# A change to a kernel

A Trainium2 kernel in Tile for eight cores. Each change is traced through the code before it is run; then its result is given, and at the end why.

## The inputs

From the reference program:

~~~python
D_MODEL = 2048
BATCH = 1
SEQ = 256
DEPTH = 1
MLA_HEADS = 8
MLA_Q_RANK = 512
MLA_KV_RANK = 256
MLA_NOPE_DIM = 128
MLA_ROPE_DIM = 64
MLA_V_DIM = 128
MLA_QK_DIM = MLA_NOPE_DIM + MLA_ROPE_DIM
MLA_Q_BLOCK = 128
MOBA_HEADS = 8
MOBA_HEAD_DIM = 128
MOBA_BLOCK = 256
MOBA_TOPK = 3
MOBA_Q_CHUNK = 32
MLA_WIDTH = MLA_HEADS * MLA_V_DIM
MOBA_WIDTH = MOBA_HEADS * MOBA_HEAD_DIM
MIX_WIDTH = MLA_WIDTH + MOBA_WIDTH
IN_SPLITS = (MLA_Q_RANK, MLA_KV_RANK, MLA_ROPE_DIM, MOBA_WIDTH, MOBA_WIDTH, MOBA_WIDTH)
IN_PROJ_DIM = sum(IN_SPLITS)
FFN_DIM = 5632
ROPE_THETA = 10000.0
NORM_EPS = 1e-6
NEG_INF = -1e30
kernel_name = "hymba_mla_moba_macaron_block"
_drawn_inputs = setup_float32
def setup_float32(seed: int = 0) -> dict:
    key = jax.random.key(0)
    ks = jax.random.split(key, 24)
    def w(k, fan_in, fan_out):
        return jax.random.normal(k, (DEPTH, fan_in, fan_out), jnp.float32) * fan_in ** -0.5
    def g(k, n):
        return 1.0 + 0.02 * jax.random.normal(k, (DEPTH, n), jnp.float32)
    return {
        "x": jax.random.normal(ks[0], (BATCH, SEQ, D_MODEL), jnp.float32),
        "ffn1_pre_g": g(ks[1], D_MODEL),
        "ffn1_w_gate": w(ks[2], D_MODEL, FFN_DIM),
        "ffn1_w_up": w(ks[3], D_MODEL, FFN_DIM),
        "ffn1_w_down": w(ks[4], FFN_DIM, D_MODEL),
        "ffn1_post_g": g(ks[5], D_MODEL),
        "mix_pre_g": g(ks[6], D_MODEL),
        "w_in": w(ks[7], D_MODEL, IN_PROJ_DIM),
        "mla_q_norm_g": g(ks[8], MLA_Q_RANK),
        "mla_kv_norm_g": g(ks[9], MLA_KV_RANK),
        "mla_w_uq": w(ks[10], MLA_Q_RANK, MLA_HEADS * MLA_QK_DIM),
        "mla_w_ukv": w(ks[11], MLA_KV_RANK, MLA_HEADS * (MLA_NOPE_DIM + MLA_V_DIM)),
        "mla_out_g": g(ks[12], MLA_WIDTH),
        "moba_out_g": g(ks[13], MOBA_WIDTH),
        "w_out": w(ks[14], MIX_WIDTH, D_MODEL),
        "mix_post_g": g(ks[15], D_MODEL),
        "ffn2_pre_g": g(ks[16], D_MODEL),
        "ffn2_w_gate": w(ks[17], D_MODEL, FFN_DIM),
        "ffn2_w_up": w(ks[18], D_MODEL, FFN_DIM),
        "ffn2_w_down": w(ks[19], FFN_DIM, D_MODEL),
        "ffn2_post_g": g(ks[20], D_MODEL),
    }
def setup_float32(seed=0):
    import zlib
    import numpy as np
    out = dict(_drawn_inputs(seed))
    spreads = {}
    factors = {'ffn1_pre_g': 3.056,
     'ffn1_post_g': 4.423,
     'mla_q_norm_g': 6.387,
     'mla_kv_norm_g': 4.056,
     'mla_out_g': 22.667,
     'moba_out_g': 21.73,
     'mix_post_g': 10.629,
     'ffn2_pre_g': 19.875,
     'ffn2_post_g': 35.069}
    for name, (base, spread) in spreads.items():
        noise = np.random.default_rng([zlib.crc32(name.encode()), seed]).standard_normal(out[name].shape)
        drawn = base * np.exp(spread * noise) if base else spread * noise
        out[name] = __import__('jax').numpy.asarray(drawn.astype(out[name].dtype))
    for name, factor in factors.items():
        out[name] = (out[name] * factor).astype(out[name].dtype)
    return out
def setup_inputs():
    return {k: jnp.asarray(v).astype(jnp.bfloat16) for k, v in setup_float32(0).items()}
~~~

## The kernel

This version passes the check below. Parts that the changes do not touch are left out, as marked.

~~~python
import contextlib
import heapq
import math
import numpy as np
import ml_dtypes
from concourse import mybir
import concourse.bass as bass
BF = mybir.dt.bfloat16
F16 = mybir.dt.float16
F32 = mybir.dt.float32
I32 = mybir.dt.int32
AF = mybir.ActivationFunctionType
# ... lines 13 to 15 left out
EPS = 1e-6
# ... lines 17 to 32 left out
def _consts():
    ident = np.eye(128, dtype=np.float32)
# ... lines 35 to 45 left out
    cb = np.concatenate([ident, rot, kst, mask, dup], axis=1).astype(ml_dtypes.bfloat16)
# ... lines 47 to 55 left out
    c2, s2 = tables(64)
    cf = np.concatenate([c1, s1, blk, m16, np.concatenate([c2, s2], axis=0)], axis=1)
    return cb, cf.astype(np.float32)
class _Sched:
    def __init__(self):
        self.free = {"P": 0.0, "V": 0.0, "A": 0.0}
        self.ev, self.blocked, self.heap, self.n = {}, {}, [], 0
    def spawn(self, gen, t, bias=0.0):
        heapq.heappush(self.heap, (t + bias, self.n, t, bias, gen))
        self.n += 1
    def signal(self, key, t):
        self.ev[key] = t
        for g, t0, bias in self.blocked.pop(key, []):
            self.spawn(g, max(t, t0), bias)
    def run(self):
        while self.heap:
            _, _, t, bias, g = heapq.heappop(self.heap)
            self.now = t
            while True:
                try:
                    k, v, *w = g.send(None)
                except StopIteration:
                    break
                if k == "S":
                    self.signal(v, t)
                    continue
                if k == "E":
                    if v in self.ev:
                        if self.ev[v] <= t:
                            continue
                        t = self.ev[v]
                    else:
                        self.blocked.setdefault(v, []).append((g, t, bias))
                        break
                elif k == "T":
                    t = max(t, v)
                elif k == "X":
                    t += v
                else:
                    s = max(t, self.free[k])
                    self.free[k] = s + v
                    t = s + v + (w[0] if w else 0.13)
                self.spawn(g, t, bias)
                break
        assert not self.blocked, list(self.blocked)
def kernel(tc, ins, outs):
    nc = tc.nc
    cb_np, cf_np = _consts()
    cb_d = nc.inline_tensor(cb_np, "c_bf")
    cf_d = nc.inline_tensor(cf_np, "c_f32")
    pid = nc.sync.partition_id()
    E = mybir.EngineType
    with contextlib.ExitStack() as st:
        st.enter_context(tc.manual_schedule(engines={E.PE, E.Activation, E.DVE, E.Pool, E.SP}))
        wp = st.enter_context(tc.sbuf_pool(name="w", bufs=1))
        ap = st.enter_context(tc.sbuf_pool(name="a", bufs=2))
        pp = st.enter_context(tc.psum_pool(name="ps", bufs=5))
        def big(h, name):
            return pp.tile([128, 512], F32, name=f"{name}_{h}", tag="big", bufs=4)
        def T(h, shape, dt, name, tag, bufs):
            return ap.tile(shape, dt, name=f"{name}_{h}", tag=f"{tag}_{h}", bufs=bufs)
        def misc(h, shape, dt, name):
            return pp.tile(shape, dt, name=f"{name}_{h}", tag=f"misc_{h}", bufs=2)
        chain = []
        def load(out, in_, ahead=6):
            i = nc.sync.dma_start(out=out, in_=in_)
            if len(chain) >= ahead:
                tc.add_manual_dep(
                    i.ins, chain[-ahead].ins.name,
                    mybir.DependencyInfo(mybir.DependencyClass.Sync, mybir.DependencyReason.DATA),
                    reason="dma throttle")
            chain.append(i)
            return i
# ... lines 129 to 131 left out
        YR = [wp.tile([128, 256], F16, name=f"YR_{h}") for h in range(2)]
        b16 = lambda t: t[:, 0:1024].bitcast(BF)
        h16 = lambda t: t[:, 0:1024].bitcast(F16)
# ... lines 135 to 137 left out
        HT = [S1[h][:].bitcast(F16).rearrange("p (r f) -> p r f", r=8) for h in range(2)]
        U1 = [h16(S2[h]).rearrange("p (r f) -> p r f", r=8) for h in range(2)]
        U2f = [S2[h][:].rearrange("p (r f) -> p r f", r=8) for h in range(2)]
        U2 = [S2[h][:].bitcast(F16).rearrange("p (t k) -> p t k", k=18) for h in range(2)]
        OG = [b16(S2[h]).rearrange("p (r f) -> p r f", r=8) for h in range(2)]
        cb = wp.tile([128, 640], BF, name="cb")
# ... lines 144 to 153 stand in the diff
                gs.append(wp.tile([128, 704], BF, name=f"g{n}_{k}", tag="wgu", bufs=37))
                us.append(wp.tile([128, 704], BF, name=f"u{n}_{k}", tag="wgu", bufs=37))
            for k in range(12):
                ds.append(dz[k // 6] if k % 6 == 5 else wp.tile([128, 1024], BF, name=f"d{n}_{k}", tag="wd", bufs=16))
            return gs, us, ds
        dz = [wp.tile([128, 1024], BF, name=f"dz{i}") for i in range(2)]
        for t in dz:
            nc.gpsimd.memset(t[64:128, :], 0.0)
        W1 = ffn_weights(1)
        W2 = ffn_weights(2)
        def load_gu(n, W, k, ahead=6):
# ... lines 165 to 167 left out
        def load_d(n, W, i, ahead=6):
# ... lines 169 to 192 left out
        for nm in ("ffn1_post_g", "mix_pre_g"):
# ... lines 194 to 211 left out
        for nm in ("mix_post_g", "ffn2_pre_g"):
# ... lines 213 to 217 left out
        for i in range(4):
            load(w_o[:, i * 4:(i + 1) * 4, :], ins["w_out"][0, i * 512:(i + 1) * 512, :].rearrange("(k p) f -> p k f", p=128), LATE)
# ... lines 220 to 224 left out
        S = _Sched()
        nc.scalar.preload_act_table_set("natural_log_exp_and_others")
        P = lambda d, l=0.2: ("P", d, l)
        V = lambda d, l=0.13: ("V", d, l)
        A = lambda d, l=0.13: ("A", d, l)
        X = lambda d: ("X", d)
# ... lines 231 to 238 stand in the diff
        dve.memset(ones[:], 1.0)
        ones_q = wp.tile([128, 1], BF, name="ones_q")
        dve.memset(ones_q[:], 1.0 / 512)
        ones_kv = wp.tile([128, 1], BF, name="ones_kv")
# ... lines 243 to 248 left out
        hb3 = [wp.tile([128, 256], BF, name=f"hb3_{h}") for h in range(2)]
        for h in range(2):
            dve.memset(hb3[h][:], 0.0)
        gT = wp.tile([128, 24], F32, name="gT")
        w_uqs = wp.tile([128, 4, 256], F16, name="w_uqs")
        w_ukvs = wp.tile([128, 2, 256], F16, name="w_ukvs")
        gh = {nm: wp.tile([128, 256], F32, name="gh_" + nm) for nm in ("ffn1_post_g", "ffn2_post_g", "G2")}
        kT_n = wp.tile([128, 256], F16, name="kT_n")
        kT_p = wp.tile([128, 256], F16, name="kT_p")
        v_a = wp.tile([128, 2, 128], F16, name="v_a")
        kT_m = wp.tile([128, 256], F16, name="kT_m")
        v_m = wp.tile([128, 2, 128], F16, name="v_m")
        X1 = [wp.tile([128, 256], F32, name=f"x1_{h}") for h in range(2)]
        X2 = [wp.tile([128, 256], F32, name=f"x2_{h}") for h in range(2)]
        X1G = [wp.tile([128, 256], F32, name=f"x1g_{h}") for h in range(2)]
# ... lines 264 to 269 stand in the diff
            lg = T(h, [128, 2], F32, "lg", "lg", 3)
            nc.scalar.activation(lg[:, 0:n], src, AF.Ln, bias=cvals[bias][:], scale=scale)
            yield A(0.17, 0.04)
            nc.scalar.activation(out, lg[:, 0:n], AF.Exp, scale=-0.5)
            for o, c, pw, f in outs:
                nc.scalar.activation(o, lg[:, c:c + 1], AF.Exp, scale=pw, bias=cvals[f][:] if f else 0.0)
            yield A(0.12 * (1 + len(outs)), 0.1)
        cc_box = []
        def send(h, key, out, in_, lat, **kw):
# ... lines 279 to 281 left out
            cc.wait_inc(sem, inc, acquire=[out])
            S.signal(("sent", key), S.now)
            return X(lat)
        def gu_mm(ps, lhs, W, c, k):
# ... lines 286 to 308 stand in the diff
                nc.scalar.activation(th, th, AF.Ln, bias=cvals["one"][:])
# ... lines 310 to 316 stand in the diff
            tp = misc(h, [128, 256], BF, "tp")
            nc.tensor.transpose(tp[:, 0:128], hb[:, 0:128], ident)
            nc.tensor.transpose(tp[:, 128:256], hb[:, 128:256], ident)
            yield P(0.14)
            dve.tensor_copy(hTt[h][:, 2 * c:2 * c + 2, :], tp[:].rearrange("p (k t) -> p k t", t=128))
            yield V(0.33)
            yield ("S", ("hT", n, h, c))
        def dn_evac(h, n, j, ps):
            if j % 2 == 0:
                nc.scalar.copy(part[h][:, j * 512:(j + 1) * 512], ps[:])
                yield A(0.48)
            else:
# ... lines 329 to 350 stand in the diff
                ps[j] = big(h, "dn")
                for k in range(4):
                    yield from part_mm(j, k)
            yield ("E", ("hT", n, h, 2))
            for j in range(3):
                for k in range(4, 6):
                    yield from part_mm(j, k)
# ... lines 358 to 378 stand in the diff
            nc.scalar.activation(jk[:, 1664:2048], x[:, 1664:2048], AF.Square, accum_out=ss[:, 2:3])
            S.free["A"] = max(S.free["A"], S.now) + 1.45
# ... lines 381 to 437 stand in the diff
            dve.tensor_scalar(gh["ffn1_post_g"][:], gvec["ffn1_post_g"][:], 0.5, None, ALU.mult)
            yield V(0.2)
            for h in range(2):
                j = T(h, [128, 256], F32, "junk", "junk", 1)
                ss = T(h, [128, 1], F32, "ss", "ss", 2)
                nc.scalar.activation(j[:], xr[h][:], AF.Square, accum_out=ss[:])
                yield A(0.4)
                ps = misc(h, [128, 1], F32, "ssp")
                mm(ps[:], lhsT=blk, rhs=ss[:], start=True, stop=True)
                yield P(0.1)
                yield from rsqrt(h, SC[h][:, 0:1], ps[:], bias="one", outs=[(SC[h][:, 1:2], 0, -1.0, "e256")])
            yield ("E", ("sent", "U10"))
            gps = misc(1, [128, 8], BF, "gps2")
            nc.tensor.transpose(gps[:], grow2[:], ident[0:8, 0:8])
            yield P(0.1)
            dve.tensor_copy(gT[:, 16:24], gps[:])
            yield V(0.1)
            for i in range(4):
                dve.tensor_scalar(w_uqs[:, i, 0:192], w_uq[:, i, :], gT[:, 16 + i:17 + i], None, ALU.mult)
                yield V(0.18, 0.0)
            dve.tensor_scalar(w_uqs[:, :, 192:224], w_uqs[:, :, 160:192], -1.0, None, ALU.mult)
            dve.tensor_copy(w_uqs[:, :, 224:256], w_uqs[:, :, 128:160])
            yield V(0.2, 0.0)
            for i in range(2):
                dve.tensor_scalar(w_ukvs[:, i, :], w_ukv[:, i, :], gT[:, 20 + i:21 + i], None, ALU.mult)
                yield V(0.2, 0.0)
            yield ("T", 65.0)
            dve.tensor_scalar(gh["ffn2_post_g"][:], gvec["ffn2_post_g"][:], 0.5, None, ALU.mult)
            yield V(0.2)
            dve.tensor_tensor(gh["G2"][:], gvec["mix_post_g"][:], gvec["ffn2_pre_g"][:], ALU.mult)
            yield V(0.3)
        def stats(h, src):
            j = T(h, [128, 256], F32, "junk", "junk", 1)
            ss = T(h, [128, 1], F32, "ss", "ss", 2)
# ... lines 472 to 488 left out
        def shard_to_cols(h, u, us):
            tp = misc(h, [128, 256], F16, "utp")
# ... lines 491 to 495 left out
        def middle(h):
            rs = yield from reduce_parts(h, 1)
            hg = T(h, [128, 256], F32, "hg", "hg", 2)
            g = stats(h, rs[:])
            yield next(g)
            dve.tensor_tensor(hg[:], rs[:], gh["ffn1_post_g"][:], ALU.mult)
            r = yield from g
            x1 = X1[h]
            dve.scalar_tensor_tensor(x1[:], hg[:], r[:], xr[h][:], ALU.mult, ALU.add)
            yield V(0.4)
            g = stats(h, x1[:])
            yield next(g)
            xg = T(h, [128, 256], F32, "hg", "hg", 2)
            dve.tensor_tensor(xg[:], x1[:], gvec["mix_pre_g"][:], ALU.mult)
            r = yield from g
            u = T(h, [128, 256], F16, "u", "u", 1)
            dve.tensor_scalar(u[:], xg[:], r[:], None, ALU.mult)
            yield V(0.25)
            us = T(h, [128, 256], F16, "us", "us", 1)
            yield from shard_to_cols(h, u[:], us[:].rearrange("p (a k) -> p a k", k=16))
            yield send(h, f"U1{h}", U1[h], us[:], 3.4, repeat="R p f -> S p R f")
            S.spawn(moba(h), S.now + 1.2, 0.3 * h)
            dve.scalar_tensor_tensor(X1G[h][:], x1[:], SC[h][:, 0:1], gvec["ffn2_pre_g"][:], ALU.mult, ALU.mult)
            yield from mla(h)
            yield from project(h)
            yield from second_norm(h)
# ... lines 522 to 525 left out
        def softmax_pv(h, ps, scale, v, col, gcol, tg):
            nk = 128 * (h + 1)
            snd = send32[h][:].bitcast(F16)
            mx = T(h, [128, 1], F32, "mx", "mx" + tg, 1)
            dve.reduce_max(mx[:], ps[:, 0:nk], axis=mybir.AxisListType.X)
            yield V(0.2 + 0.13 * h)
            nm = T(h, [128, 1], F32, "nm", "nm" + tg, 1)
            dve.tensor_scalar(nm[:], mx[:], scale, -1.0, ALU.mult, ALU.mult)
            yield V(0.07)
            p = T(h, [128, 256], F16, "p", "p" + tg, 1)
            rs = T(h, [128, 1], F32, "rs", "rs" + tg, 1)
            nc.scalar.activation(p[:, 0:nk], ps[:, 0:nk], AF.Exp, bias=nm[:], scale=scale, accum_out=rs[:])
            yield A(0.3 + 0.13 * h)
            ri = T(h, [128, 1], F32, "ri", "ri" + tg, 1)
            dve.reciprocal(ri[:], rs[:])
            yield V(0.07)
            dgi = T(h, [128, 128], F16, "dgi", "dgi" + tg, 1)
            dve.tensor_scalar(dgi[:], ident16[:], ri[:], None, ALU.mult)
            yield V(0.15)
            tp = misc(h, [128, 256], F32, "ptp")
            for b in range(h + 1):
                mm(tp[:, b * 128:(b + 1) * 128], lhsT=p[:, b * 128:(b + 1) * 128], rhs=dgi[:], start=True, stop=True)
            yield P(0.07 * (h + 1))
            pT = T(h, [128, 256], F16, "pT", "pT" + tg, 1)
            dve.tensor_copy(pT[:, 0:nk], tp[:, 0:nk])
            yield V(0.2 + 0.13 * h)
            o = misc(h, [128, 128], F32, "o")
            for b in range(h + 1):
                mm(o[:], lhsT=v[:, b, :], rhs=pT[:, b * 128:(b + 1) * 128], start=(b == 0), stop=(b == h))
            yield P(0.07 * (h + 1))
            sq = T(h, [128, 128], BF, "sq", "sq" + tg, 1)
            nc.scalar.activation(sq[:], o[:], AF.Square)
            dve.tensor_scalar(snd[:, col * 128:(col + 1) * 128], o[:], gT[:, gcol:gcol + 1], None, ALU.mult)
            yield V(0.2)
            s2 = misc(h, [128, 1], F32, "s2")
            mm(s2[:], lhsT=sq[:], rhs=ones[:], start=True, stop=True)
            yield P(0.07)
            dve.tensor_copy(send32[h][:, 128 + col:129 + col], s2[:])
            yield V(0.07)
            yield ("S", ("head", h, col))
        def moba(h):
            ts = slice(h * 128, (h + 1) * 128)
            u = u1(h)
            yield ("E", ("lat", h))
            qk = big(h, "qk")
            for i, w in enumerate((w_q, w_k)):
                for k in range(16):
                    mm(qk[:, i * 128:(i + 1) * 128], lhsT=w[:, k, :], rhs=u(k), start=(k == 0), stop=(k == 15))
                    if k % 4 == 3:
                        yield P(0.34, 0.0)
            yield X(0.15)
            qb = T(h, [128, 256], F16, "qb", "qb", 1)
            nc.scalar.copy(qb[:], qk[:, 0:256])
            yield A(0.27)
            mm(qk[:, 256:512], lhsT=rot, rhs=qb[:], start=True, stop=True)
            yield P(0.13)
            t1 = T(h, [128, 2, 128], F16, "t1", "t1", 1)
            t2 = T(h, [128, 2, 128], F16, "t2", "t2", 1)
            nc.gpsimd.tensor_tensor(t1[:], qb[:].rearrange("p (i t) -> p i t", i=2), cosT[:, ts].unsqueeze(1).to_broadcast([128, 2, 128]), ALU.mult)
            dve.tensor_tensor(t2[:], qk[:, 256:512].rearrange("p (i t) -> p i t", i=2), sinT[:, ts].unsqueeze(1).to_broadcast([128, 2, 128]), ALU.mult)
            yield V(0.35)
            yield X(0.4)
            dve.tensor_tensor(kT_m[:, ts], t1[:, 1, :], t2[:, 1, :], ALU.add)
            yield V(0.15)
            vp = misc(h, [128, 128], F32, "vp")
            for k in range(16):
                mm(vp[:], lhsT=u(k), rhs=w_v[:, k, :], start=(k == 0), stop=(k == 15))
                if k % 4 == 3:
                    yield P(0.34, 0.0)
            yield X(0.15)
            nc.scalar.copy(v_m[:, h, :], vp[:])
            yield A(0.2)
            sm = big(h, "sm")
            if h:
                for i, t in enumerate((t1, t2)):
                    mm(sm[:, 0:128], lhsT=t[:, 0, :], rhs=kT_m[:, 0:128], start=(i == 0), stop=(i == 1))
            for i, t in enumerate((t1, t2)):
                mm(sm[:, ts], lhsT=t[:, 0, :], rhs=kT_m[:, ts], start=(i == 0), stop=False)
            mm(sm[:, ts], lhsT=ident, rhs=mask, start=False, stop=True)
            yield P(0.25 + 0.14 * h)
            yield from softmax_pv(h, sm, 128 ** -0.5, v_m, 1, 23, "m")
        def mla(h):
            ts = slice(h * 128, (h + 1) * 128)
            u = u1(h)
            lp = misc(h, [128, 128], F32, "lp")
            for k in range(16):
                mm(lp[:], lhsT=w_lat[:, k, :], rhs=u(k), start=(k == 0), stop=(k == 15))
            yield P(1.4)
            yield ("S", ("lat", h))
            ls = T(h, [128, 128], F16, "ls", "ls", 1)
            nc.scalar.copy(ls[:], lp[:])
            yield A(0.2)
            C = CT[h]
            yield send(h, f"CT{h}", C[:], ls[:], 3.1, repeat="R p f -> S p R f")
            sq = T(h, [128, 6, 128], BF, "csq", "csq", 1)
            nc.scalar.activation(sq[:, 4:6, :], C[:, 4:6, :], AF.Square)
            nc.scalar.activation(sq[:, 0:4, :], C[:, 0:4, :], AF.Square)
            pr = big(h, "pr")
            kp, qp = pr[:, 0:256], pr[:, 256:384]
            for i in range(2):
                mm(kp, lhsT=C[:, 4 + i, :], rhs=w_ukvs[:, i, :], start=(i == 0), stop=(i == 1))
            yield P(0.26)
            st_ = misc(h, [128, 2], F32, "st")
            for i in range(2):
                mm(st_[:, 0:1], lhsT=sq[:, 4 + i, :], rhs=ones_kv[:], start=(i == 0), stop=(i == 1))
            kr = T(h, [128, 128], F16, "kr", "kr", 1)
            nc.scalar.copy(kr[:], kp[:, 0:128])
            yield P(0.1)
            pe = big(h, "pe")
            for i in range(4):
                mm(pe[:, 0:128], lhsT=w_uqs[:, i, 128:256], rhs=C[:, i, :], start=(i == 0), stop=(i == 3))
            mm(pe[:, 128:256], lhsT=kst, rhs=C[:, 6, :], start=True, stop=True)
            for i in range(4):
                mm(qp, lhsT=w_uqs[:, i, 0:128], rhs=C[:, i, :], start=(i == 0), stop=(i == 3))
            for i in range(4):
                mm(st_[:, 1:2], lhsT=sq[:, i, :], rhs=ones_q[:], start=(i == 0), stop=(i == 3))
            rb = T(h, [128, 2], F32, "rb", "rb", 1)
            sc = T(h, [128, 1], F32, "sc", "scq", 1)
            yield from rsqrt(h, rb[:], st_[:], outs=[(sc[:], 1, -0.5, "s192")])
            dgk = T(h, [128, 128], F16, "dgk", "dgk", 1)
            dve.tensor_scalar(dgk[:], ident16[:], rb[:, 0:1], None, ALU.mult)
            yield V(0.15)
            mm(pe[:, 256:384], lhsT=kr[:], rhs=dgk[:], start=True, stop=True)
            tq = T(h, [128, 2, 128], F16, "tq", "tq", 1)
            dve.tensor_tensor(tq[:], pe[:, 0:256].rearrange("p (i t) -> p i t", i=2), cmT[:, ts].unsqueeze(1).to_broadcast([128, 2, 128]), ALU.mult)
            qn = T(h, [128, 128], F16, "qn", "qn", 1)
            nc.scalar.copy(qn[:], qp)
            yield V(0.35)
            mm(pe[:, 384:512], lhsT=dup, rhs=tq[:, 1, :], start=True, stop=True)
            nc.scalar.copy(kT_n[:, ts], pe[:, 256:384])
            yield P(0.07)
            nc.scalar.copy(kT_p[:, ts], pe[:, 384:512])
            nc.scalar.activation(v_a[:, h, :], kp[:, 128:256], AF.Copy, scale=rb[:, 0:1])
            yield A(0.2)
            sa = big(h, "sa")
            if h:
                mm(sa[:, 0:128], lhsT=qn[:], rhs=kT_n[:, 0:128], start=True, stop=False)
                mm(sa[:, 0:128], lhsT=tq[:, 0, :], rhs=kT_p[:, 0:128], start=False, stop=True)
            mm(sa[:, ts], lhsT=ident, rhs=mask, start=True, stop=False)
            mm(sa[:, ts], lhsT=qn[:], rhs=kT_n[:, ts], start=False, stop=False)
            mm(sa[:, ts], lhsT=tq[:, 0, :], rhs=kT_p[:, ts], start=False, stop=True)
            yield P(0.25 + 0.14 * h)
            yield from softmax_pv(h, sa, sc[:], v_a, 0, 22, "a")
        def project(h):
            yield ("E", ("head", h, 0))
            yield ("E", ("head", h, 1))
            yield send(h, f"HT{h}", HT32[h], send32[h][:], 3.3, repeat="R p f -> S p R f")
            yp = big(h, "yp")
            rr = T(h, [128, 2], F32, "rr2", "rr2", 1)
            dve.reduce_sum(rr[:], HT32[h][:, :, 128:130].rearrange("p r c -> p c r"), axis=mybir.AxisListType.X)
            for r in range(8):
                mm(yp[:, 256:512], lhsT=HT[h][:, r, 128:256], rhs=w_o[:, 8 + r, :], start=(r == 0), stop=(r == 7))
            yield P(0.2, 0.05)
            yield from rsqrt(h, rr[:], rr[:], 1.0 / 1024)
            yield P(1.1, 0.0)
            for r in range(8):
                mm(yp[:, 0:256], lhsT=HT[h][:, r, 0:128], rhs=w_o[:, r, :], start=(r == 0), stop=(r == 7))
            yield P(0.7, 0.0)
            yt = T(h, [128, 256], F32, "yt", "hg", 2)
            nc.scalar.activation(yt[:], yp[:, 256:512], AF.Copy, scale=rr[:, 1:2])
            yield P(0.6)
            y = T(h, [128, 256], F16, "y", "u", 1)
            dve.scalar_tensor_tensor(y[:], yp[:, 0:256], rr[:, 0:1], yt[:], ALU.mult, ALU.add)
            yield V(0.4)
            yield send(h, f"YR{h}", YR[h][:], y[:], 2.2, rearrange="R (S a) f -> S (a R) f")
        def second_norm(h):
            yr = YR[h]
            yg = T(h, [128, 256], F32, "yg", "hg", 2)
            ygs = T(h, [128, 256], F32, "ygs", "hg", 2)
            g = stats(h, yr[:])
            yield next(g)
            dve.scalar_tensor_tensor(ygs[:], yr[:], SC[h][:, 0:1], gh["G2"][:], ALU.mult, ALU.mult)
            nc.gpsimd.tensor_tensor(yg[:], yr[:], gvec["mix_post_g"][:], ALU.mult)
            r = yield from g
            u = T(h, [128, 256], F16, "u", "u", 1)
            dve.scalar_tensor_tensor(u[:], ygs[:], r[:], X1G[h][:], ALU.mult, ALU.add)
            yield V(0.4, 0.0)
            dve.scalar_tensor_tensor(X2[h][:], yg[:], r[:], X1[h][:], ALU.mult, ALU.add)
            us = us2[h]
            j = T(h, [128, 256], F32, "junk", "junk", 1)
            ss = T(h, [128, 1], F32, "ss", "ss", 2)
# ... lines 707 to 710 left out
            yield send(h, f"U2{h}", U2f[h], us[:], 3.4, repeat="R p f -> S p R f")
            yield ("S", ("U2", h))
            M = T(h, [128, 8, 16], F32, "M", "M", 1)
            dve.tensor_tensor(M[:], U2f[h][:, :, 8].unsqueeze(2).to_broadcast([128, 8, 16]), m16.unsqueeze(1).to_broadcast([128, 8, 16]), ALU.mult)
            yield V(0.3)
            yield X(0.4)
            ps = misc(h, [128, 1], F32, "r2p")
            mm(ps[:], lhsT=M[:].rearrange("p r a -> p (r a)"), rhs=ones_d[:], start=True, stop=True)
            yield P(0.1)
            lg = T(h, [128, 2], F32, "lg", "lg", 3)
            nc.scalar.activation(lg[:, 0:1], ps[:], AF.Ln)
            yield A(0.15, 0.04)
# ... lines 723 to 729 stand in the diff
            yield ("E", ("U2", 0))
            for c in range(3):
                yield from gu(0, 2, c, u2(0), W2, R2[0])
            yield from dn(0, 2, W2)
            yield ("E", ("U2", 1))
            for c in range(3):
                yield from gu(1, 2, c, u2(1), W2, R2[1])
            yield from dn(1, 2, W2)
        def final(h):
            rs = yield from reduce_parts(h, 2)
            hg = T(h, [128, 256], F32, "hg", "hg", 2)
            g = stats(h, rs[:])
            yield next(g)
            dve.tensor_tensor(hg[:], rs[:], gh["ffn2_post_g"][:], ALU.mult)
            r = yield from g
            o = T(h, [128, 256], BF, "xo", "us", 1)
            dve.scalar_tensor_tensor(o[:], hg[:], r[:], X2[h][:], ALU.mult, ALU.add)
            yield V(0.4)
            yield send(h, f"OG{h}", OG[h], o[:], 2.5, repeat="R p f -> S p R f")
            nc.sync.dma_start(
                out=outs[0][0, h * 128:(h + 1) * 128, :].rearrange("(r a) (q f) -> (a q) r f", a=16, f=256),
                in_=OG[h])
        KEYS = [k + str(h) for h in range(2) for k in ("rv1", "U1", "CT", "HT", "YR", "U2", "rv2", "OG")]
        def opener():
            yield ("E", ("prep", 0))
            yield ("E", ("prep", 1))
            nc.scalar.preload_act_table_set("exp_and_others")
            cc = st.enter_context(tc.collective(
                replica_groups=GROUP, sems=len(KEYS),
# ... lines 759 to 765 stand in the diff
~~~

## The check

Each version is built for the chip and then run in the instruction-level simulator with its race detector on. The run must end, and the outputs must be finite and agree with the reference within bounds. A version can fail by a data race, a semaphore race, a deadlock, NaN or inf, wrong values, a read of memory that it has not written, or a refusal by the build. The simulator fills memory that was never written with NaN and refuses most reads of bytes that still belong to an earlier tile. Tile gives a tile its slot at its first write; tiles of one tag take their slots in the order in which the code first writes them, while other ready work may be reordered; a deadlock over slots is found when the kernel is built.

## Change 1, to the kernel above

~~~diff
--- before.py
+++ after.py
@@ -144,10 +144,10 @@
         ident, rot, kst, mask, dup = (cb[:, i * 128:(i + 1) * 128] for i in range(5))
         grow = wp.tile([16, 128], BF, name="grow")
         grow2 = wp.tile([8, 128], BF, name="grow2")
+        load(cb[:, 0:128], cb_d[:, 0:128])
+        load(grow[0:16, :], ins["ffn1_pre_g"][0, :].rearrange("(k p) -> k p", p=128))
         load(xin[0][:, 0:1024], ins["x"][0, 0:128, 0:1024])
-        nc.scalar.dma_start(out=cb[:, 0:128], in_=cb_d[:, 0:128])
         load(xin[0][:, 1024:2048], ins["x"][0, 0:128, 1024:2048])
-        nc.scalar.dma_start(out=grow[0:16, :], in_=ins["ffn1_pre_g"][0, :].rearrange("(k p) -> k p", p=128))
         def ffn_weights(n):
             gs, us, ds = [], [], []
             for k in range(16):
@@ -231,8 +231,10 @@
         mm = nc.tensor.matmul
         dve = nc.vector
         ident16 = wp.tile([128, 128], F16, name="ident16")
+        zero = wp.tile([128, 256], BF, name="zero")
+        dve.memset(zero[:], 0.0)
         cvals = {}
-        for nm, val in (("eps", EPS), ("one", 1.0), ("c40", 40.0), ("s192", -0.5 * math.log(192.0)), ("e256", math.log(256 * EPS))):
+        for nm, val in (("eps", EPS), ("one", 1.0), ("half", math.log(0.5)), ("c40", 40.0), ("s192", -0.5 * math.log(192.0)), ("e256", math.log(256 * EPS))):
             cvals[nm] = wp.tile([128, 1], F32, name="cv_" + nm)
             dve.memset(cvals[nm][:], val)
         ones = wp.tile([128, 1], BF, name="ones")
@@ -264,6 +266,7 @@
         SC = [wp.tile([128, 2], F32, name=f"sc_{h}") for h in range(2)]
         part = [wp.tile([128, 2048], BF, name=f"part_{h}") for h in range(2)]
         hTt = [wp.tile([128, 6, 128], BF, name=f"hT_{h}") for h in range(2)]
+        R1 = [wp.tile([128, 4], F32, name=f"r1_{h}") for h in range(2)]
         R2 = [wp.tile([128, 2], F32, name=f"r2_{h}") for h in range(2)]
         def rsqrt(h, out, src, scale=1.0, bias="eps", outs=()):
             n = src.shape[1]
@@ -286,23 +289,22 @@
             c0, cw = CHUNKS[c]
             mm(ps[:, 0:cw], lhsT=lhs, rhs=W[0][k][:, c0:c0 + cw], start=(k == 0), stop=False)
             mm(ps[:, 256:256 + cw], lhsT=lhs, rhs=W[1][k][:, c0:c0 + cw], start=False, stop=(k == 15))
-            return P(2 * cw / (1950 if S.now > 22 else 1250), 0.0)
-        def silu(h, n, c, ps, r=None):
+            return P(2 * cw / (1950 if S.now > 13 else 1250), 0.0)
+        def silu(h, n, c, ps, r):
             c0, cw = CHUNKS[c]
             th = T(h, [128, 256], F32, "th", "th", 3)
-            if r is not None:
-                yield ("E", ("r2", h))
+            yield ("E", ("r", n, h))
             th = th[:, 0:cw]
             hb = hb3[h] if c == 2 else T(h, [128, 256], BF, "hb", "hb", 2)
-            if (n, h) == (1, 0) or (n, h, c) == (1, 1, 0):
-                nc.scalar.activation(th, ps[:, 0:cw], AF.Tanh, scale=0.5)
+            if n == 1 and (h, c) != (1, 2):
+                nc.scalar.activation(th, ps[:, 0:cw], AF.Tanh, scale=r[:, 2:3])
                 yield A(0.27, 0.1)
                 dve.scalar_tensor_tensor(th, th, 1.0, ps[:, 0:cw], ALU.add, ALU.mult)
                 yield V(0.4, 0.06)
-                dve.scalar_tensor_tensor(hb[:, 0:cw], th, 0.5, ps[:, 256:256 + cw], ALU.mult, ALU.mult)
+                dve.scalar_tensor_tensor(hb[:, 0:cw], th, r[:, 3:4], ps[:, 256:256 + cw], ALU.mult, ALU.mult)
                 yield V(0.4)
             else:
-                nc.scalar.activation(th, ps[:, 0:cw], AF.Relu, bias=cvals["c40"][:], scale=1.0 if r is None else r[:, 0:1])
+                nc.scalar.activation(th, ps[:, 0:cw], AF.Relu, bias=cvals["c40"][:], scale=r[:, 0:1])
                 yield A(0.42, 0.02)
                 nc.scalar.activation(th, th, AF.Exp, bias=cvals["c40"][:], scale=-1.0)
                 yield A(0.4, 0.02)
@@ -310,7 +312,7 @@
                 yield A(0.4, 0.02)
                 nc.scalar.activation(th, th, AF.Exp, scale=-1.0)
                 yield A(0.4, 0.06)
-                dve.scalar_tensor_tensor(th, th, 1.0 if r is None else r[:, 1:2], ps[:, 0:cw], ALU.mult, ALU.mult)
+                dve.scalar_tensor_tensor(th, th, r[:, 1:2], ps[:, 0:cw], ALU.mult, ALU.mult)
                 yield V(0.4, 0.06)
                 dve.tensor_tensor(hb[:, 0:cw], th, ps[:, 256:256 + cw], ALU.mult)
                 yield V(0.36)
@@ -329,22 +331,20 @@
                 dve.tensor_copy(part[h][:, j * 512:(j + 1) * 512], ps[:])
                 yield V(0.6)
             yield ("S", ("dn", n, h, j))
-        def gu(h, n, c, lhs, W, r=None, arr=None):
+        def gu(h, n, c, lhs, W, r):
             ps = big(h, "gu")
             for k in range(16):
-                if arr:
-                    yield ("T", arr(k))
                 yield gu_mm(ps, lhs(k), W, c, k)
             S.spawn(silu(h, n, c, ps, r), S.now + 0.3)
-        def dn(h, n, W, arr=None):
+        def dn_mm(h, W, ps, j, k):
+            mm(ps[:], lhsT=hTt[h][:, k, :], rhs=W[2][j // 2 * 6 + k][:, j % 2 * 512:(j % 2 + 1) * 512], start=(k == 0), stop=(k == 5))
+            return P(0.263, 0.0)
+        def dn(h, n, W):
             ps = {}
             def part_mm(j, k):
-                if arr:
-                    yield ("T", arr(j // 2 * 6 + k))
-                mm(ps[j][:], lhsT=hTt[h][:, k, :], rhs=W[2][j // 2 * 6 + k][:, j % 2 * 512:(j % 2 + 1) * 512], start=(k == 0), stop=(k == 5))
-                yield P(0.263, 0.0)
+                yield dn_mm(h, W, ps[j], j, k)
                 if k == 5:
-                    S.spawn(dn_evac(h, n, j, ps[j]), S.now + 0.45)
+                    S.spawn(dn_evac(h, n, j, ps[j]), S.now + 0.2)
             for c in range(2):
                 yield ("E", ("hT", n, h, c))
             for j in range(3):
@@ -358,21 +358,38 @@
             ps[3] = big(h, "dn")
             for k in range(6):
                 yield from part_mm(3, k)
-        xT = [part[h][:].bitcast(F16).rearrange("p (k t) -> p k t", k=16) for h in range(2)]
+        xT = [part[h][:].rearrange("p (k t) -> p k t", k=16) for h in range(2)]
         def consts():
-            yield ("T", 12.4)
-            dve.tensor_copy(ident16[:], ident)
-            yield V(0.2)
-            yield ("T", 13.2)
+            warm = misc(0, [128, 256], F32, "warm")
+            for _ in range(11):
+                mm(warm[:], lhsT=zero[:, 0:128], rhs=zero[:], start=True, stop=True)
+            yield ("T", 10.9)
             gps = misc(0, [128, 16], BF, "gps")
             nc.tensor.transpose(gps[:], grow[:], ident[0:16, 0:16])
             yield P(0.1)
             dve.tensor_copy(gT[:, 0:16], gps[:])
             yield V(0.1)
             yield ("S", "gT")
+            dve.tensor_copy(ident16[:], ident)
+            yield V(0.1)
         def prep(h, t0):
-            yield ("T", t0)
             x, jk = xin[h], b16(S2[h])
+            yield ("E", "gT")
+            for i in range(4):
+                yield ("T", t0 + (0.85 if h == 0 and i > 1 else 0.0))
+                tp = misc(h, [128, 4, 128], F32, "xtp")
+                for k in range(4):
+                    kk = i * 4 + k
+                    mm(tp[:, k, :], lhsT=x[:, kk * 128:(kk + 1) * 128], rhs=ident, start=True, stop=True)
+                yield P(0.3)
+                nd = 3 - i % 2
+                k0 = i * 4
+                dve.tensor_tensor(xT[h][:, k0:k0 + nd, :], tp[:, 0:nd, :], gT[:, k0:k0 + nd].unsqueeze(2).to_broadcast([128, nd, 128]), ALU.mult)
+                for k in range(nd, 4):
+                    nc.scalar.activation(xT[h][:, k0 + k, :], tp[:, k, :], AF.Copy, scale=gT[:, k0 + k:k0 + k + 1])
+                S.free["V"] = max(S.free["V"], S.now) + 0.15 * nd + 0.05
+                yield A(0.252 * (4 - nd))
+                yield ("S", ("x", h, i))
             ss = T(h, [128, 4], F32, "ss1", "ss1", 1)
             nc.scalar.activation(jk[:, 0:1024], x[:, 0:1024], AF.Square, accum_out=ss[:, 0:1])
             dve.scalar_tensor_tensor(jk[:, 1024:1664], x[:, 1024:1664], 1.0, x[:, 1024:1664], ALU.mult, ALU.mult, accum_out=ss[:, 1:2])
@@ -381,57 +398,59 @@
             yield V(0.75, 0.75)
             dve.tensor_scalar(ss[:, 3:4], ss[:, 0:1], ss[:, 1:2], ss[:, 2:3], ALU.add, ALU.add)
             yield V(0.2)
-            rr = T(h, [128, 1], F32, "ms", "ms", 2)
-            yield from rsqrt(h, rr[:], ss[:, 3:4], 1.0 / 2048)
-            yield ("E", "gT")
-            dg = T(h, [128, 128], F16, "dg", "dg", 1)
-            dve.tensor_scalar(dg[:], ident16[:], rr[:], None, ALU.mult)
-            yield V(0.15)
-            for i in range(4):
-                tp = misc(h, [128, 4, 128], F32, "xtp")
-                for k in range(4):
-                    kk = i * 4 + k
-                    mm(tp[:, k, :], lhsT=x[:, kk * 128:(kk + 1) * 128], rhs=dg[:], start=True, stop=True)
-                yield P(0.43 if h == 0 else 0.3)
-                nd = 2 if i % 2 == 0 else 1
-                k0 = i * 4
-                dve.tensor_tensor(xT[h][:, k0:k0 + nd, :], tp[:, 0:nd, :], gT[:, k0:k0 + nd].unsqueeze(2).to_broadcast([128, nd, 128]), ALU.mult)
-                for k in range(nd, 4):
-                    nc.scalar.activation(xT[h][:, k0 + k, :], tp[:, k, :], AF.Copy, scale=gT[:, k0 + k:k0 + k + 1])
-                S.free["V"] = max(S.free["V"], S.now) + 0.15 * nd + 0.05
-                yield A(0.252 * (4 - nd))
-                yield ("S", ("x", h, i))
+            R = R1[h]
+            yield from rsqrt(h, R[:, 0:1], ss[:, 3:4], 1.0 / 2048, outs=[
+                (R[:, 1:2], 0, -1.0, None), (R[:, 2:3], 0, -0.5, "half"), (R[:, 3:4], 0, -1.0, "half")])
+            yield ("S", ("r", 1, h))
             yield ("S", ("prep", h))
         def arr_gu1(k):
-            return 14.8 + 1.09 * k + (1.6 if k >= 3 else 0)
+            return 13.5 + 1.09 * k + (1.6 if k >= 3 else 0)
         def arr_dn1(i):
-            return 32.8 + 0.8 * (i + 1)
-        def ffn1():
-            lhs = [lambda k: xT[0][:, k, :], lambda k: xT[1][:, k, :]]
-            ps = [big(0, "gu"), big(0, "gu"), big(0, "gu"), big(1, "gu")]
-            LAG = 8
-            for k in range(16 + LAG):
-                if k < 16:
-                    yield ("E", ("x", 0, k // 4))
-                    yield ("T", arr_gu1(k))
-                    for c in range(3):
-                        yield gu_mm(ps[c], lhs[0](k), W1, c, k)
-                    if k == 15:
-                        for c in range(3):
-                            S.spawn(silu(0, 1, c, ps[c]), S.now + 0.3)
-                if k >= LAG:
-                    yield ("E", ("x", 1, (k - LAG) // 4))
-                    yield gu_mm(ps[3], lhs[1](k - LAG), W1, 0, k - LAG)
-            S.spawn(silu(1, 1, 0, ps[3]), S.now + 0.3)
-            yield from dn(0, 1, W1, arr_dn1)
-            yield from gu(1, 1, 1, lhs[1], W1)
-            yield from gu(1, 1, 2, lhs[1], W1)
+            return 31.4 + 0.8 * (i + 1)
+        def ffn1a():
+            ps = [big(0, "gu") for _ in range(3)]
+            yield ("S", "a")
+            for k in range(16):
+                yield ("E", ("x", 0, k // 4))
+                yield ("T", arr_gu1(k))
+                for c in range(3):
+                    yield gu_mm(ps[c], xT[0][:, k, :], W1, c, k)
+            for c in range(3):
+                S.spawn(silu(0, 1, c, ps[c], R1[0]), S.now + 0.3)
+            for half in range(2):
+                ps = [None, None]
+                for k in range(6):
+                    if k % 2 == 0:
+                        yield ("E", ("hT", 1, 0, k // 2))
+                    yield ("T", arr_dn1(half * 6 + k))
+                    for j in range(2):
+                        if k == 0:
+                            ps[j] = big(0, "dn")
+                        yield dn_mm(0, W1, ps[j], half * 2 + j, k)
+                for j in range(2):
+                    S.spawn(dn_evac(0, 1, half * 2 + j, ps[j]), S.now + 0.2)
+        def ffn1b():
+            yield ("E", "a")
+            ps = [big(1, "gu"), misc(1, [128, 512], F32, "gu")]
+            for k in range(16):
+                yield ("E", ("x", 1, k // 4))
+                yield ("T", arr_gu1(k))
+                for c in range(2):
+                    yield gu_mm(ps[c], xT[1][:, k, :], W1, c, k)
+            for c in range(2):
+                S.spawn(silu(1, 1, c, ps[c], R1[1]), S.now + 0.3)
+            ps = big(1, "gu")
+            for k in range(16):
+                yield gu_mm(ps, xT[1][:, k, :], W1, 2, k)
+            S.spawn(silu(1, 1, 2, ps, R1[1]), S.now + 0.3)
             yield from dn(1, 1, W1)
             for i in (5, 11):
                 load_d(2, W2, i, LATE)
         def late_consts():
             yield ("E", "open")
             yield ("E", ("hT", 1, 1, 0))
+            yield ("E", ("hT", 1, 1, 1))
+            yield ("E", ("hT", 1, 0, 2))
             nc.scalar.preload_act_table_set("natural_log_exp_and_others")
             yield A(1.3)
             yield ("T", 45.2)
@@ -723,7 +742,7 @@
             nc.scalar.activation(R2[h][:, 0:1], lg[:, 0:1], AF.Exp, scale=-0.5)
             nc.scalar.activation(R2[h][:, 1:2], lg[:, 0:1], AF.Exp, scale=-1.0)
             yield A(0.3, 0.05)
-            yield ("S", ("r2", h))
+            yield ("S", ("r", 2, h))
         def u2(h):
             return lambda k: U2[h][:, :, k]
         def ffn2():
@@ -759,7 +778,7 @@
                 shared_outs=[t[:] for t in (*S1, *S2, *CT, *YR)]))
             cc_box[:] = [cc, dict(zip(KEYS, cc.sems))]
             yield ("S", "open")
-        for gen, bias in ((consts(), 0), (prep(0, 11.8), 0), (prep(1, 20.0), 0), (ffn1(), 0.1), (opener(), 0), (late_consts(), 0.3),
-                          (middle(0), 0), (middle(1), 0.3), (ffn2(), 0.1), (final(0), 0.3), (final(1), 0)):
+        for gen, bias in ((consts(), 0), (prep(0, 11.5), 0), (prep(1, 17.1), 0), (ffn1a(), 0.1), (ffn1b(), 0.8), (opener(), 0), (late_consts(), 0.3),
+                          (middle(0), 0), (middle(1), 0.3), (ffn2(), 1.0), (final(0), 0.3), (final(1), 0)):
             S.spawn(gen, 0.0, bias)
         S.run()
~~~

### Trace

1. Hunks in order.
 - Loads: `cb[:, 0:128]` and `grow` move from the scalar queue to `load`, ahead of `xin[0]`.
 - Consts: new `zero` [128,256] BF, memset to 0, and a new `cvals["half"]`.
 - `R1`: two [128,4] F32 tiles.
 - `silu`: `r` mandatory, waits on `("r", n, h)`; the tanh path covers all of n=1 except (1,2).
 - `gu`/`dn`: `arr` removed, `dn_mm` split out, evacuation spawned at +0.2.
 - `xT` becomes the BF `part` tile; `consts` warms PE through `misc_0`.
 - `prep`: raw transposes first, statistics afterwards, into `R1`.
 - `ffn1` becomes `ffn1a` and `ffn1b`; one `gu` tile sits in `misc_1`.
 - `late_consts` waits on more keys; `r2` is renamed; biases change.

2. Loads. `load` adds a dependency only once `len(chain) >= 6`. The constants now precede x on one queue. Their consumers on PE are the transpose of `grow`, and matmuls on `ident`. Both read tiles whose DMA is emitted earlier, so Tile orders them by semaphore. Only columns 0:128 of `cb` are needed here.

3. Algebra of the deferred norm. Is the scale right after x is left unnormalised? Gate and up are now g and u without r. The wanted value is silu(r g)·r u = 0.5·(1+tanh(r g/2))·r²·g·u. The code gives tanh with `scale=r[:, 2:3]`, then (th+1)·g, then `r[:, 3:4]`·th·u. With lg = ln(ms+eps), column 2 is exp(-0.5 lg + ln 0.5) = r/2, and column 3 is exp(-lg + ln 0.5) = r²/2. Both match.

4. The other branch, (n,h,c) = (1,1,2): Relu(r g + 40), Exp(-(·)+40) = exp(-r g), Ln(1+·), Exp(-·) = sigmoid(r g). Then `r[:, 1:2]` = exp(-lg) = r², times g, times u. Right. The `rsqrt` tuples are (out, column 0, power, bias key), with None giving 0.0; `src` is `ss[:, 3:4]`, so n = 1 and column 0 of `lg` exists. `R1` has four columns, all written before `("S", ("r", 1, h))`.

5. Is r on the right axis? `ss` is summed along the free dim of x, whose partitions are tokens. `gu_mm` uses `lhsT=xT[...]` = [d, tokens], so PSUM partitions are tokens. A [128,1] scalar per token fits.

6. The transpose. `mm(tp[:, k, :], lhsT=x[...], rhs=ident)` gives x.T, fp32, 4·128·4 = 2048 bytes, one bank. Each has `start=True`, which by the Trainium skill (PSUM) clears bits across the bank and not data; no group here accumulates over two matmuls, so nothing is lost. Evacuation with nd: i=0 gives 3 on DVE, 1 on ACT; i=1 gives 2 and 2; i=3 gives 2 and 2. All 16 slices are written. DVE has one PSUM input and an SBUF broadcast; legal. DVE and ACT both read that bank, and Tile serialises a same-bank pair within a tensor.

7. `xT` in BF holds [128,16,128] = 2048 elements, matching `part`. Precision falls from fp16 to bf16 for x·g, about 2^-9 relative, comparable with the bf16 weights. Is `xT` overwritten too early? `dn_evac(0,1,j)` writes `part[0]` only after `ffn1a` has emitted all 16 k; `dn_evac(1,1,j)` comes after chunk 2 of h=1 has read `xT[1]`. Write-after-read is tracked.

8. `warm`: 11 matmuls on `zero`, memset on DVE earlier; operands BF, output [128,256] F32 in a `misc_0` slot. Never read, so it is released after its writes. `gps` and then the xtp tiles take their turns.

9. Could `misc_1` (2 slots) lock? First writes: xtp0, then `("S", ("x",1,0))`; prep(1) has bias 0 against 0.8, so xtp1 probably follows, then the `gu` tile. At that point xtp0's evacuation is already emitted, so `gu` takes its slot. xtp2 needs xtp1's slot, whose evacuation precedes it in code. Slots come from a free pool, so no xtp tile is tied to the held slot. `gu` holds one slot until silu(1,1,1)'s second DVE op; transpose tile `tp` of silu(1,1,0) uses the other. That release needs ACT, DVE and `R1`, not a later PE instruction.

10. `big` (4 slots). `ffn1a` writes 3, `ffn1b` 1: full. The fifth is either `ffn1b`'s chunk 2 or dn j=0. Silu on h=0, at model times after its spawn: tanh c0, c1, c2 at 0.3 to 1.1; c0's last PSUM read is emitted near 1.1, c1's near 1.5, c2's near 2.3; c0's hT copy only after that. So when `("hT",1,0,0)` releases dn, all three h=0 tiles have emitted their last reads. If chunk 2 writes earlier, it waits on DVE reads that lie before any hT copy in the DVE queue, hence on no later PE work.

11. Second half of `ffn1a`: j=2 may be written at t+0.1, before the evacuations at t+0.2, when PE is behind. Then slots hold dn0, dn1, chunk 2 and `gu` c0 of h=1; that last is free, its silu having been emitted microseconds before. j=3 comes 0.263 later, after both evacuations are emitted. Closed.

12. Interleaving j=0,1 over k in `ffn1a`: separate tiles and banks, so one `start=(k == 0)` does not clear the other's bits. hT chunks: k=0,1→0, 2,3→1, 4,5→2, each waited at even k. Weight index `j // 2 * 6 + k` with j = 2·half + {0,1} matches the old mapping.

13. `dz` sharing: `ds[5]` and `ds[11]` are the same tiles for W1 and W2. `ffn1b` ends with `load_d(2, W2, i, LATE)`. Could that be emitted before `ffn1a`'s k=5 reads? If so h=0 would read the wrong weights. `ffn1a`'s last read is gated at 31.4+0.8·12 = 41.0. `ffn1b` after k=15 (at or after 31.45) still has 16·0.197 = 3.2 of chunk 2, a silu of about 3, and 24·0.263 = 6.3 of dn, sharing PE with dn of h=0 at bias 0.1 against 0.8. From 31.45 PE has about 3.2+6.3+6.3 = 15.8, so `ffn1b` ends near 47 and the favoured `ffn1a` near 41 to 43. The margin is several microseconds.

14. Activation tables: `late_consts` now waits for (1,1,0), (1,1,1), (1,0,2), so the tanh calls are out before the preload. The Ln of silu(1,1,2) may come earlier; per the Trainium skill (ScalarE), the back end puts a load before every activation that needs one. Cost only.

15. Remaining: `ident16` is copied after gT, long before `dgi`. `("r", 2, h)` is signalled in `second_norm`. The removed `arr` arguments have no callers left. `dg` (2×256 bytes) and `ms` go, `zero` (512 bytes) comes; space is level. `ffn2` bias 1.0 only lets the other h go first; its dn holds three `big` tiles with chunk 2 as the fourth, as printed before.

16. Weighing: no fault found. The riskiest access is h=0's read of `dz` against the W2 reload, ordered by emission only; `return 31.4 + 0.8 * (i + 1)` with bias 0.1, against `yield from dn(1, 1, W1)` before the loads, closes it. Next is the `misc_1` bank, closed by evacuation before each next xtp. The forecast is a pass.

Verdict before the run: it passes the check (chance of passing: 85 in 100).

### Result

The version deadlocked.

~~~text
concourse.bass_interp.DeadlockException: Deadlock detected!
Tile pr_0_943 (needed by I-944, InstMatmult from kernel.py::645) is waiting for a slot of tag 'big' of pool 'ps' (bufs=4); all of that tag's slots are held by dn_1_847, dn_1_867, dn_1_878, qk_0_902.
If the tiles on a line above must be live at the same time, raise bufs= for their tag or give some of them another tag.
Core 0, ins I-945, InstMatmult from kernel.py::645 deadlocked waiting for instruction I-944, InstMatmult from kernel.py::645 to start in instruction I-945
Core 0, ins I-948, InstMatmult from kernel.py::599 deadlocked waiting for instruction I-945, InstMatmult from kernel.py::645 to start in instruction I-948
Core 0, ins I-950, InstMatmult from kernel.py::649 deadlocked waiting for instruction I-948, InstMatmult from kernel.py::599 to start in instruction I-950
Core 0, ins I-951, InstMatmult from kernel.py::649 deadlocked waiting for instruction I-950, InstMatmult from kernel.py::649 to start in instruction I-951
Core 0, ins I-953, InstTensorCopy from kernel.py::651 deadlocked waiting for instruction I-945, InstMatmult from kernel.py::645 to complete in instruction I-953
Core 0, ins I-957, InstTensorTensor from kernel.py::604 deadlocked waiting for instruction I-948, InstMatmult from kernel.py::599 to complete in instruction I-957
Core 0, ins I-959, InstMatmult from kernel.py::655 deadlocked waiting for instruction I-944, InstMatmult from kernel.py::645 to start in instruction I-959
Core 0, ins I-959, InstMatmult from kernel.py::655 deadlocked waiting for instruction I-951, InstMatmult from kernel.py::649 to start in instruction I-959
Core 0, ins I-960, InstMatmult from kernel.py::655 deadlocked waiting for instruction I-944, InstMatmult from kernel.py::645 to start in instruction I-960
Core 0, ins I-960, InstMatmult from kernel.py::655 deadlocked waiting for instruction I-959, InstMatmult from concourse/kern
~~~

## Trying a fix

I-944 is the first write of `pr` in `mla(0)`, and it finds all four `big` slots held by three `dn_1` tiles and `qk_0`. `dn(1, 1, W1)` opens j=0, 1, 2 with k=0..3 and then waits for `("hT", 1, 1, 2)`, so the three are likely those, with k=4, 5 and their evacuations emitted behind I-944. `qk_0` stays held too: its rotation, I-948, and its last read, I-957, come after I-944. Live at once are 3+1+1=5. Nothing orders half 0's middle after half 1's down projection; the split into `ffn1b()` with bias 0.8, its chunk 2 last, likely set it off. The message is cut after I-960. A repair must keep `qk` and `pr` behind those evacuations; an event before each first write does so for any timing.

~~~diff
--- before.py
+++ after.py
@@ -587,4 +587,6 @@
             u = u1(h)
             yield ("E", ("lat", h))
+            for j in range(4):
+                yield ("E", ("dn", 1, 1, j))
             qk = big(h, "qk")
             for i, w in enumerate((w_q, w_k)):
@@ -640,4 +642,6 @@
             nc.scalar.activation(sq[:, 4:6, :], C[:, 4:6, :], AF.Square)
             nc.scalar.activation(sq[:, 0:4, :], C[:, 0:4, :], AF.Square)
+            for j in range(4):
+                yield ("E", ("dn", 1, 1, j))
             pr = big(h, "pr")
             kp, qp = pr[:, 0:256], pr[:, 256:384]
~~~

Each `dn_evac` signals after its copy is emitted, and `ffn1b` waits for nothing from `moba` or `mla`, so the added events form no cycle. All dn_1 reads then precede `qk_0` and `pr_0` in the queues, leaving `qk`, `pr` and `pe`, three of four slots, for half 0. The risk is that the halves move closer, where half 1 could add tiles, or that a later slot fault was hidden. The inference about unemitted evacuations also remains unproven. Chance of passing: 66 in 100.

The patched version passed the check.

The pass bears out that the order of `qk` and `pr` against the h=1 evacuations of the first FFN was the fault; it does not single out the bias or prove either wait alone, and the patched version was not run on a chip. The "must" in the try says too much: a repair has only to bring the five live tiles down to four, and a wait before `pr` alone was not tested. The patch cures the fault and keeps the change, giving up the freedom to emit `qk` and `pr` earlier; j=3 may be more order than needed. `pr`, `pe` and `qk` of both halves, and those of half 1 with the half 0 tiles of `ffn2`, still share 'big' by model time alone.

## Why change 1 failed

The rule comes from the code and the message: 'big' has `bufs=4`, the schedule is manual, and matmuls start in emission order, so a first write must not be emitted ahead of a matmul that the reads which free its slot wait for. `_Sched` models engine time and events but no slots. Before the change one `ffn1` generator at bias 0.1 ran both halves, with half 1's down projection after half 0's, but no printed event put `middle(0)` behind `dn(1, 1, W1)` either; the model times happened to give an order that fits in four slots.

On a chip. The build stops while the instructions are being ordered, so no program exists and nothing reaches a chip.

The trace in hindsight. Step 10 went wrong: it counted 'big' only inside the first FFN. Step 11 also stopped there, and no step set `dn(1, 1, W1)` against `middle(0)`, although `qk`, `pr`, `pe`, `sm`, `sa` and `yp` take slots of the same tag.

Step 13's end "near 47" counted only FFN work on PE and left `middle(0)` out. Its own figures put h=0 done at 41 to 43, and the diff gives `ffn1b()` bias 0.8 against 0 for `middle(0)`. Whether that bias alone was enough was not tested.

Step 15 looked at the bias of `ffn2`, while steps 9 and 13 weighed that of `ffn1b` only against `prep(1)` and `ffn1a`. Step 16 therefore ranked the `dz` read and the `misc_1` bank as the main risks, left 'big' out, and forecast a pass.

In the kernel before the change `dn` and `mla` take the same tiles, and no line there counts slots either. The patched version does not count them: it adds events for this one meeting. The `dz` risk of step 13 is not what the message reports.

To carry over. When a change splits a generator or alters its bias in a hand-ordered schedule, list every tile of a shared PSUM tag that any concurrently runnable generator can open. Check that no instruction which frees the slot for a first write on the in-order matmul queue waits, directly or through other engines, for a matmul emitted after that write.
